# A change to a kernel

A Trainium2 kernel in Tile. Each change is traced through the code before it is run; then its result is given, and at the end why.

## The inputs

From the reference program:

~~~python
D_MODEL = 2048
BATCH = 1
SEQ = 256
DEPTH = 1
DEC_BATCH = 8
DEC_SEQ = 8
PAST_LEN = 2048
PAGE_SIZE = 128
MIX_WIDTH = D_MODEL
RET_HEADS = 4
RET_DK = 256
RET_DV = 256
RET_WIDTH = RET_HEADS * RET_DV
RET_CHUNK = 128
ROPE_BASE = 10000.0
POOL_WINDOWS = (2, 4, 8, 16)
POOL_GROUPS = len(POOL_WINDOWS)
POOL_WIDTH = MIX_WIDTH - RET_WIDTH
POOL_GC = POOL_WIDTH // POOL_GROUPS
POOL_BUF = max(POOL_WINDOWS) - 1
D_FF = int(math.ceil(8 * D_MODEL / 3 / 256) * 256)
IN_WIDTH = 2 * RET_HEADS * RET_DK + 2 * RET_WIDTH + POOL_WIDTH
EPS = 1e-6
kernel_name = "hybrid_retention_pool_decoder_step"
_drawn_inputs = setup_inputs
def setup_inputs(seed: int = 0) -> dict:
    key = jax.random.key(seed)
    ks = jax.random.split(key, 20)
    f32 = jnp.float32
    def nrm(k, shape, scale):
        return jax.random.normal(k, shape, f32) * scale
    return {
        "x_prompt": nrm(ks[0], (BATCH, SEQ, D_MODEL), 1.0),
        "x_sample": nrm(ks[1], (DEC_BATCH, DEC_SEQ, D_MODEL), 1.0),
        "state_ret": nrm(ks[2], (DEC_BATCH, RET_HEADS, RET_DK, RET_DV), 0.1),
        "state_pool": nrm(ks[3], (DEC_BATCH, POOL_BUF, POOL_WIDTH), 1.0),
        "norm_mix_pre": 1.0 + nrm(ks[4], (D_MODEL,), 0.02),
        "norm_mix_post": 1.0 + nrm(ks[5], (D_MODEL,), 0.02),
        "w_in": nrm(ks[6], (D_MODEL, IN_WIDTH), D_MODEL ** -0.5),
        "ret_norm_w": 1.0 + nrm(ks[7], (RET_WIDTH,), 0.02),
        "w_pool": nrm(ks[8], (POOL_GROUPS, POOL_GC, POOL_GC), POOL_GC ** -0.5),
        "pool_scale": 1.0 + nrm(ks[9], (POOL_WIDTH,), 0.02),
        "w_out": nrm(ks[10], (MIX_WIDTH, D_MODEL), MIX_WIDTH ** -0.5),
        "norm_ffn_pre": 1.0 + nrm(ks[11], (D_MODEL,), 0.02),
        "norm_ffn_post": 1.0 + nrm(ks[12], (D_MODEL,), 0.02),
        "w_gate": nrm(ks[13], (D_MODEL, D_FF), D_MODEL ** -0.5),
        "w_up": nrm(ks[14], (D_MODEL, D_FF), D_MODEL ** -0.5),
        "w_down": nrm(ks[15], (D_FF, D_MODEL), D_FF ** -0.5),
    }
def setup_inputs(seed=0):
    import zlib
    import numpy as np
    out = dict(_drawn_inputs(seed))
    spreads = {}
    factors = {'norm_mix_post': 3.322,
     'ret_norm_w': 6.109,
     'pool_scale': 4.177,
     'norm_ffn_pre': 3.485,
     'norm_ffn_post': 5.024}
    for name, (base, spread) in spreads.items():
        noise = np.random.default_rng([zlib.crc32(name.encode()), seed]).standard_normal(out[name].shape)
        drawn = base * np.exp(spread * noise) if base else spread * noise
        out[name] = __import__('jax').numpy.asarray(drawn.astype(out[name].dtype))
    for name, factor in factors.items():
        out[name] = (out[name] * factor).astype(out[name].dtype)
    return out
~~~

## The kernel

This version passes the check below.

~~~python
from contextlib import ExitStack
import numpy as np
import concourse.bass as bass
import concourse.tile as tile
from concourse import mybir
from concourse.masks import make_identity
from concourse._compat import with_exitstack
F32 = mybir.dt.float32
F32R = mybir.dt.float32r
AF = mybir.ActivationFunctionType
ALU = mybir.AluOpType
PSUM = bass.MemoryType.PSUM
P = 128
D = 2048
KT = D // P
T = 320
TP = 256
TS = 64
NB = 8
NS = 8
H = 4
DK = 256
FF = 5632
EPS = 1e-6
WINDOWS = (2, 4, 8, 16)
PB = 15
SEG = PB + NS
EXT = PB + TP + NB * SEG
N_IN = 10
N_GU = 22
WIDE = 2
PHASES = (6, 5, 6, 5)
AHEAD = (2, 3)
WARM = 11
N_POOL = 2
N_ADDED = 5
RAW = 4
FINE = 2
VEC = {}
_at = 0
for _n, _w in (("mix_pre", 16), ("mix_post", 16), ("ffn_pre", 16), ("ffn_post", 16), ("ret_w", 8), ("pool_s", 8)):
    VEC[_n] = (_at, _w)
    _at += _w
N_VEC = _at
CON = {}
_at = 0
for _n, _w in (("mask_s", 4 * TS), ("kdec", 8), ("kdec_s", 4), ("qdec", 4), ("sel", TS), ("rcnt", 4 * PB)):
    CON[_n] = (_at, _w)
    _at += _w
N_CON = _at
def _constants():
    f32 = np.float32
    inv_freq = f32(1) / (10000.0 ** (np.arange(0, DK, 2, dtype=np.float64) / DK)).astype(f32)
    pos = np.concatenate([np.arange(TP), np.repeat(2048 + np.arange(NS), NB)]).astype(f32)
    ang = (inv_freq[:, None] * pos[None, :]).astype(f32).astype(np.float64)
    trig = np.concatenate([np.cos(ang), np.sin(ang)], axis=1).astype(f32)
    con = np.zeros((P, N_CON), np.float64)
    mask = np.zeros((H, P, P + TP), np.float64)
    lg = np.log(1.0 - 2.0 ** (-5.0 - np.arange(H)))
    ks = DK ** -0.5
    j = np.arange(P)[:, None]
    i = np.arange(TP)[None, :]
    for h in range(H):
        mask[h, :, P:] = np.where(i >= j, np.exp((i - j) * lg[h]), 0.0) * ks
        a = CON["mask_s"][0] + TS * h
        sj = np.arange(TS)[:, None]
        si = np.arange(TS)[None, :]
        ok = (sj % NB == si % NB) & (si >= sj)
        con[:TS, a : a + TS] = np.where(ok, np.exp((si - sj) // NB * lg[h]), 0.0) * ks
        for t in range(2):
            con[:, CON["kdec"][0] + 2 * h + t] = np.exp((TP - 1 - (np.arange(P) + P * t)) * lg[h]) * ks
        con[:TS, CON["kdec_s"][0] + h] = np.exp((NS - 1 - np.arange(TS) // NB) * lg[h]) * ks
        con[:16, CON["qdec"][0] + h] = np.exp((np.arange(16) % NS + 1) * lg[h])
    r = np.arange(P)
    con[r, CON["sel"][0] + r % NS * NB + r // 16] = 1.0
    for g, w in enumerate(WINDOWS):
        a = CON["rcnt"][0] + PB * g
        con[:, a : a + PB] = 1.0 / np.minimum(np.arange(PB) + 1, w)[None, :]
    decay = [float(np.exp(NS * x)) for x in lg]
    return trig, con.astype(f32), mask.astype(f32), decay
@with_exitstack
def layer_kernel(ctx, tc, x, vec, trig, con, mask, pool_in, s_ret, w_in, w_pool, w_out, w_gu, w_dn,
                 y, o_rp, o_pp, o_rs, o_ps, decay):
    nc = tc.nc
    const = ctx.enter_context(tc.tile_pool(name="const", bufs=1))
    slots = ctx.enter_context(tc.tile_pool(name="slots", bufs=1))
    wp = ctx.enter_context(tc.tile_pool(name="wp", bufs=4))
    keep = ctx.enter_context(tc.tile_pool(name="keep", bufs=1))
    dram = ctx.enter_context(tc.tile_pool(name="dram", bufs=4, space=bass.MemoryType.DRAM))
    psm = ctx.enter_context(tc.tile_pool(name="psm", bufs=5, space=PSUM))
    psa = ctx.enter_context(tc.tile_pool(name="psa", bufs=3, space=PSUM))
    vec_t = const.tile([P, N_VEC], F32, name="vec_t")
    nc.gpsimd.dma_start(out=vec_t, in_=vec)
    con_t = const.tile([P, N_CON], F32, name="con_t")
    ones = const.tile([P, P], F32, name="ones")
    nc.vector.memset(ones, 1.0)
    eps_t = const.tile([P, 1], F32, name="eps_t")
    nc.vector.memset(eps_t, EPS)
    ident = const.tile([P, P], F32, name="ident")
    make_identity(nc, ident)
    first = const.tile([P, 1], F32, name="first")
    def col(name, i, p=P):
        a = VEC[name][0] + i
        return vec_t[:p, a : a + 1]
    def cst(name, lo, n, p=P):
        a = CON[name][0] + lo
        return con_t[:p, a : a + n]
    def aux(name):
        return psa.tile([P, 512], F32, tag="aux", name=name)
    def keep_warm(n, name):
        ps = aux(f"warm_{name}")
        for i in range(n):
            nc.tensor.matmul(ps[:, :P], ones, ones, start=True, stop=True)
    def block(dtype, tag, name, width, **kw):
        flat = wp.tile([P, 2 * 512], dtype, tag=tag, name=f"{tag[1:] if tag[0] == 'w' else tag}_{name}", **kw)
        return flat[:, : 2 * width].rearrange("p (k x) -> p k x", k=2)
    def halves(src, name, step=2, between=None):
        hi = block(F32R, "whi", name, src.shape[2])
        lo = block(F32R, "wlo", name, src.shape[2])
        for k in range(0, 2, step):
            ks = slice(k, k + step)
            nc.scalar.copy(hi[:, ks], src[:, ks])
            if between:
                between()
            nc.vector.tensor_tensor(lo[:, ks], src[:, ks], hi[:, ks].bitcast(F32), op=ALU.subtract)
        return hi, lo
    def mm3(ps, w, x_, start, stop):
        (wh, wl), (xh, xl) = w, x_
        nc.tensor.matmul(ps, wh, xh, start=start, stop=False)
        nc.tensor.matmul(ps, wh, xl, start=False, stop=False)
        nc.tensor.matmul(ps, wl, xh, start=False, stop=stop)
    def mm2(ps, w, xh, start):
        nc.tensor.matmul(ps, w[0], xh, start=start, stop=False)
        nc.tensor.matmul(ps, w[1], xh, start=False, stop=False)
    queue, raws, parts = [], {}, {}
    at = dict(load=0, split=0, use=0, ahead=AHEAD[0])
    def next_weights(between=None):
        at["use"] += 1
        prepare(between)
        return parts.pop(at["use"] - 1)
    def prepare(between=None):
        while at["split"] < min(at["use"] + at["ahead"], len(queue)):
            while at["load"] < min(at["split"] + RAW, len(queue)):
                n = at["load"]
                src, name, before, _ = queue[n]
                raws[n] = block(F32, "raw", name, src.shape[2], bufs=RAW)
                step = 1 if n < FINE else 2
                for k in range(0, 2, step):
                    if before:
                        before(k, step)
                    at["last"] = nc.sync.dma_start(out=raws[n][:, k : k + step], in_=src[:, k : k + step])
                at["load"] += 1
            n = at["split"]
            if queue[n][3]:
                queue[n][3]()
            parts[n] = halves(raws.pop(n), queue[n][1], 1 if n < FINE else 2, between)
            at["split"] += 1
    def spread(stages, n):
        done = 0
        for c in range(n):
            while done * (n - 1) < len(stages) * (c + 1) and done < len(stages):
                stages[done]()
                done += 1
            yield
    def project(xh, xl, kts, name, stages=(), feed=None, late=0, blocks=4):
        accs = [psm.tile([P, 512], F32, tag="acc", name=f"acc_{name}_{b}") if b < 5 else aux(f"acc_{name}_{b}")
                for b in range(blocks)]
        n = len(kts) // 2
        steps = spread(stages, n)
        rest = []
        for c in range(n):
            ws = [next_weights(feed and (lambda: feed(c)))]
            if blocks > 4:
                ws.append(next_weights())
            pairs = [(b, k) for b in range(blocks) for k in range(2)]
            if c < late:
                pairs.sort(key=lambda bk: bk[1])
            for i, (b, k) in enumerate(pairs):
                hi, lo = ws[b // 4]
                bs = slice(b % 4 * P, b % 4 * P + P)
                kt = kts[2 * c + k]
                group = dict(start=c == 0 and k == 0, stop=c == n - 1 and k == 1)
                if c >= late:
                    mm3(accs[b][:, :T], (hi[:, k, bs], lo[:, k, bs]), (xh[:, kt, :], xl[:, kt, :]), **group)
                    continue
                mm2(accs[b][:, :T], (hi[:, k, bs], lo[:, k, bs]), xh[:, kt, :], start=group["start"])
                rest.append((accs[b][:, :T], hi[:, k, bs], xl[:, kt, :]))
                if i % blocks == blocks - 1 or i == len(pairs) - 1:
                    while rest:
                        nc.tensor.matmul(*rest.pop(0), start=False, stop=group["stop"])
            next(steps)
        return [a[:, :T] for a in accs]
    def rsqrt(alloc, out, total, width, name):
        y0, a = alloc(f"y0_{name}"), alloc(f"a_{name}")
        nc.scalar.activation(y0, total, AF.Abs_reciprocal_sqrt, scale=1.0 / width)
        nc.vector.tensor_tensor(a, y0, y0, op=ALU.mult)
        nc.vector.scalar_tensor_tensor(a, total, -0.5 / width, a, op0=ALU.mult, op1=ALU.mult)
        nc.vector.scalar_tensor_tensor(out, a, 1.5, y0, op0=ALU.add, op1=ALU.mult)
    def add_eps(out, acc, sq, width):
        nc.vector.scalar_tensor_tensor(out, acc, EPS * width / P, sq, op0=ALU.add, op1=ALU.add)
    late = {}
    def slot(i, dtype, name, n=KT):
        return slots.tile([P, n, T], dtype, tag=f"s{i}", name=name)
    xw_h = slot(0, F32R, "xw_h")
    xw_l = slot(1, F32R, "xw_l")
    mi_h = slot(2, F32R, "mi_h")
    mi_l = slot(3, F32R, "mi_l")
    hf_order = [6, 7, 0, 1, 2, 3, 4, 5]
    hf_kts = [2 * c + k for c in hf_order for k in range(2)]
    order = list(range(2 * H)) + [14, 15, 12, 13, 10, 11, 8, 9]
    with ExitStack() as ret_ctx:
        rp = ret_ctx.enter_context(tc.tile_pool(name="rp", bufs=1))
        def t320(name):
            return rp.tile([P, T], F32, tag="t320", name=name, bufs=4)
        def t640(name):
            return rp.tile([P, 2, T], F32, tag="t640", name=name, bufs=5)
        def s_raw(name):
            return rp.tile([P, 4, DK], F32, tag="s_raw", name=name, bufs=4)
        def ext(flat):
            return flat[:, : 2 * EXT].rearrange("p (a e) -> p a e", a=2)
        ssq = rp.tile([P, 2, 2, T], F32R, tag="cat_q", name="ssq").bitcast(F32)[:, 0]
        xts = {}
        def x_load(c, k, step):
            if k == 0:
                flat = s_raw(f"xt_{c}").rearrange("p a e -> p (a e)")
                xts[c] = flat[:, : 2 * T].rearrange("p (a t) -> p a t", a=2)
            eng = nc.scalar if c < FINE else nc.sync
            ins = eng.dma_start(out=xts[c][:, k : k + step], in_=x[:, 2 * c + k : 2 * c + k + step, :]).ins
            if c == FINE - 1 and k == 2 - step:
                with tc.issue_after(ins):
                    nc.scalar.activation(first, eps_t, AF.Abs_reciprocal_sqrt)
        def x_split(c):
            xt = xts.pop(c)
            for k in range(2):
                kt = 2 * c + k
                if c >= FINE:
                    nc.scalar.mul(xw_h[:, kt, :], xt[:, k, :], col("mix_pre", kt))
                else:
                    nc.vector.tensor_scalar(xw_h[:, kt, :], xt[:, k, :], col("mix_pre", kt), None, op0=ALU.mult)
                nc.vector.scalar_tensor_tensor(xw_l[:, kt, :], xt[:, k, :], col("mix_pre", kt),
                                               xw_h[:, kt, :].bitcast(F32), op0=ALU.mult, op1=ALU.subtract)
            if c == 0:
                nc.scalar.activation(ssq, xt, AF.Square)
            else:
                nc.scalar.activation(xt, xt, AF.Square)
                if c == 1:
                    add_eps(ssq, ssq, xt, D / 2)
                else:
                    nc.vector.tensor_tensor(ssq, ssq, xt, op=ALU.add)
        for g in [*range(2 * H), 2 * H + 1, 2 * H]:
            for c in range(8):
                queue.append((w_in[g, c], f"in{g}_{c}", (lambda k, step, c=c: x_load(c, k, step)) if g == 0 else None,
                              (lambda c=c: x_split(c)) if g == 0 else None))
        def x_again(i):
            if i == 0:
                late["x_t"] = slot(1, F32, "x_t")
            with tc.issue_after(at["last"].ins):
                nc.sync.dma_start(out=late["x_t"][:, 2 * i : 2 * i + 2], in_=x[:, 2 * i : 2 * i + 2])
        for og in range(4):
            for c in range(8):
                i = 8 * og + c - 12
                queue.append((w_out[og, order[2 * c] // 2], f"wo{og}_{c}",
                              (lambda k, step, i=i: x_again(i)) if 0 <= i < KT // 2 else None, None))
        g0 = 0
        for ph, ng in enumerate(PHASES):
            if ph == 0:
                rest = w_gu[WIDE].rearrange("c p (u k) x -> u c p (k x)", u=WIDE)
                for u in range(WIDE):
                    for c in hf_order:
                        queue.append((w_gu[u, c], f"gu{u}_{c}", None, None))
                        queue.append((rest[u, c].rearrange("p (k x) -> p k x", k=2), f"gu{u}_{c}r", None, None))
            g1 = g0 if ph else WIDE + 1
            queue += [(w_gu[g, c], f"gu{g}_{c}", None, None) for g in range(g1, g0 + ng) for c in hf_order]
            queue += [(w_dn[og, g0 + c], f"dn{ph}_{og}_{c}", None, None) for og in range(4) for c in range(ng)]
            g0 += ng
        r_x = rp.tile([P, T], F32, name="r_x")
        p_prompt = rp.tile([P, 8, PB], F32, name="p_prompt")
        cs = rp.tile([P, T], F32, name="cs")
        sn = rp.tile([P, T], F32, name="sn")
        def x_norm():
            tot = aux("tot_x")
            for k in range(2):
                nc.tensor.matmul(tot[:, :T], ones, ssq[:, k], start=k == 0, stop=k == 1)
            trig_t = t640("trig_t")
            with tc.issue_after(at["last"].ins):
                nc.sync.dma_start(out=trig_t, in_=trig)
            rsqrt(t320, r_x, tot[:, :T], D, "x")
            nc.vector.tensor_tensor(cs, trig_t[:, 0, :], r_x, op=ALU.mult)
            nc.vector.tensor_tensor(sn, trig_t[:, 1, :], r_x, op=ALU.mult)
        def rope(pq, pk, name):
            tmp, out = [], []
            for i, (p1, p2) in enumerate((pq, pk)):
                r = t640(f"{name}_r{i}")
                a1, a2 = t320(f"{name}_a{i}"), t320(f"{name}_b{i}")
                nc.vector.tensor_tensor(r[:, 0], p1, cs, op=ALU.mult)
                nc.vector.tensor_tensor(a1, p1, sn, op=ALU.mult)
                nc.vector.tensor_tensor(a2, p2, sn, op=ALU.mult)
                nc.vector.tensor_tensor(r[:, 1], p2, cs, op=ALU.mult)
                tmp.append((r, a1, a2))
            for i, (r, a1, a2) in enumerate(tmp):
                nc.vector.tensor_tensor(r[:, 0], r[:, 0], a2, op=ALU.subtract)
                nc.vector.tensor_tensor(r[:, 1], r[:, 1], a1, op=ALU.add)
                cat = rp.tile([P, 2, 2, T], F32R, tag=f"cat_{'qk'[i]}", name=f"{name}_cat{i}")
                nc.scalar.copy(cat[:, :, 0, :], r)
                nc.vector.tensor_tensor(cat[:, :, 1, :], r, cat[:, :, 0, :].bitcast(F32), op=ALU.subtract)
                out.append((r, cat))
            return out
        s_raws, kept_state = {}, {}
        def s_load(n):
            if n < 4 * H:
                s_raws[n] = s_raw(f"s_raw{n}")
                nc.gpsimd.dma_start(out=s_raws[n], in_=s_ret[n // 4, n % 4])
        def split2(hi, lo, src):
            nc.scalar.copy(hi, src)
            nc.vector.tensor_tensor(lo, src, hi.bitcast(F32), op=ALU.subtract)
        def split2_scaled(hi, lo, src, scale):
            nc.scalar.mul(hi, src, scale)
            nc.vector.scalar_tensor_tensor(lo, src, scale, hi.bitcast(F32), op0=ALU.mult, op1=ALU.subtract)
        def cross(h, bp, q_s, x_d):
            raw = s_raws[4 * h + bp]
            hi, lo = halves(raw.rearrange("p (k x) e -> p k (x e)", k=2), f"s{h}_{bp}")
            ps = aux(f"cr{h}_{bp}")
            for b in range(2):
                for t in range(2):
                    for n_, s_ in enumerate((lo, hi)):
                        nc.tensor.matmul(ps[:16, b * DK : b * DK + DK],
                                         q_s[:, t, 2 * bp + b].rearrange("p s j -> p (s j)"),
                                         s_[:, b, t * DK : t * DK + DK],
                                         start=t == 0 and n_ == 0, stop=t == 1 and n_ == 1)
            cr = rp.tile([16, 2, DK], F32, tag="cr", name=f"cr_sb{h}_{bp}")
            nc.scalar.mul(cr, ps[:16].rearrange("p (b e) -> p b e", b=2), cst("qdec", h, 1, 16))
            nc.gpsimd.dma_start(out=x_d[2 * bp : 2 * bp + 2].rearrange("b r e -> r b e"), in_=cr)
        def head(h, accs_qk, project_vg):
            (q_r, q_c), (k_r, k_c) = rope(accs_qk[:2], accs_qk[2:], f"qk{h}")
            msk = rp.tile([P, 384], F32, tag="msk", name=f"msk{h}")
            if h:
                nc.gpsimd.dma_start(out=msk, in_=mask[h])
            else:
                with tc.issue_after(at["last"].ins):
                    nc.sync.dma_start(out=msk, in_=mask[h])
            x_d = dram.tile([NB, 16, DK], F32, tag="x_d", name=f"x_d{h}")
            kv_d = dram.tile([4, NS, NB, 2, DK], F32R, tag="kv_d", name=f"kv_d{h}")
            smp = rp.tile([TS, 2, 2, DK], F32R, tag="smp", name=f"smp{h}")
            ktok = keep.tile([P, 2, 2, DK], F32R, tag="ktok", name=f"ktok{h}")
            q_s = rp.tile([P, 2, NB, 2, NS], F32R, tag="q_s", name=f"q_s{h}")
            sd = rp.tile([P, 2, TP], F32, tag="st", name=f"sd{h}")
            sd_h = rp.tile([P, 2, TP], F32R, tag="sd_h", name=f"sd_h{h}")
            sd_l = rp.tile([P, 2, TP], F32R, tag="sd_l", name=f"sd_l{h}")
            sds = rp.tile([TS, TS], F32, tag="sds", name=f"sds{h}")
            def k_tokens():
                ps = aux(f"tpk{h}")
                for t in range(2):
                    for e in range(2):
                        nc.tensor.transpose(ps[:, t * DK + e * P : t * DK + e * P + P],
                                            k_r[:, e, t * P : t * P + P], ident)
                for t in range(2):
                    split2_scaled(ktok[:, 0, t], ktok[:, 1, t], ps[:, t * DK : t * DK + DK], cst("kdec", 2 * h + t, 1))
            def scores():
                ps = aux(f"sc{h}")
                for jt in range(2):
                    js = slice(jt * P, jt * P + P)
                    for t in range(2):
                        mm3(ps[:, jt * TP : jt * TP + TP], (k_c[:, t, 0, js], k_c[:, t, 1, js]),
                            (q_c[:, t, 0, :TP], q_c[:, t, 1, :TP]), start=t == 0, stop=t == 1)
                for jt in range(2):
                    nc.vector.tensor_tensor(sd[:, jt], ps[:, jt * TP : jt * TP + TP],
                                            msk[:, P * (1 - jt) : P * (1 - jt) + TP], op=ALU.mult)
                split2(sd_h, sd_l, sd)
            def k_sample():
                ps = aux(f"tps{h}")
                for e in range(2):
                    nc.tensor.transpose(ps[:TS, e * P : e * P + P], k_r[:, e, TP:T], ident)
                split2_scaled(smp[:, 1, 0], smp[:, 1, 1], ps[:TS, :DK], cst("kdec_s", h, 1, TS))
                for t in range(2):
                    qt = q_r[:, t, TP:].rearrange("p (j b) -> p b j", b=NB)
                    split2(q_s[:, t, :, 0], q_s[:, t, :, 1], qt)
            def sample_scores():
                ps = aux(f"scs{h}")
                for t in range(2):
                    mm3(ps[:TS, :TS], (k_c[:, t, 0, TP:T], k_c[:, t, 1, TP:T]),
                        (q_c[:, t, 0, TP:T], q_c[:, t, 1, TP:T]), start=t == 0, stop=t == 1)
                nc.vector.tensor_tensor(sds, ps[:TS, :TS], cst("mask_s", TS * h, TS, TS), op=ALU.mult)
            if h == 0:
                s_load(2)
                s_load(3)
            accs = project_vg([k_sample, k_tokens, scores, sample_scores] +
                              [lambda bp=bp: cross(h, bp, q_s, x_d) for bp in range(3)])
            v_t = t640(f"v_t{h}")
            g_t = t640(f"g_t{h}")
            for e in range(2):
                nc.vector.tensor_tensor(v_t[:, e, :], accs[e], r_x, op=ALU.mult)
            for e in range(2):
                nc.vector.tensor_tensor(g_t[:, e, :], accs[2 + e], r_x, op=ALU.mult)
            nc.scalar.activation(g_t, g_t, AF.Silu)
            vtok = keep.tile([P, 2, 2, DK], F32R, tag="vtok", name=f"vtok{h}")
            vs_f = rp.tile([TS, DK], F32, tag="vs_f", name=f"vs_f{h}")
            o_t = t640(f"o_t{h}")
            kv = rp.tile([P, 2, 2, DK], F32R, tag="kv", name=f"kv{h}")
            def v_sample():
                ps = aux(f"tvs{h}")
                for e in range(2):
                    nc.tensor.transpose(ps[:TS, e * P : e * P + P], v_t[:, e, TP:T], ident)
                nc.vector.tensor_copy(vs_f, ps[:TS, :DK])
                split2(smp[:, 0, 0], smp[:, 0, 1], ps[:TS, :DK])
                for q in range(4):
                    both = smp.rearrange("p a s e -> p (a s) e")[:, q % 2 : 3 + q // 2 : 2 + q // 2 - q % 2]
                    nc.gpsimd.dma_start(out=kv_d[q].rearrange("j b a e -> (j b) a e"), in_=both)
                for bp in range(4):
                    kv_load(bp)
            def kv_load(bp):
                nc.gpsimd.dma_start(out=kv[32 * bp : 32 * bp + 32],
                                    in_=kv_d.rearrange("q j b a e -> (q j) b a e")[:, 2 * bp : 2 * bp + 2])
            def v_tokens():
                ps = aux(f"tpv{h}")
                for t in range(2):
                    for e in range(2):
                        nc.tensor.transpose(ps[:, t * DK + e * P : t * DK + e * P + P],
                                            v_t[:, e, t * P : t * P + P], ident)
                split2(vtok[:, 0], vtok[:, 1], ps.rearrange("p (t e) -> p t e", t=2))
            def outputs():
                po = aux(f"o{h}")
                for e in range(2):
                    es = slice(e * P, e * P + P)
                    for jt in range(2):
                        mm3(po[:, e * TP : e * TP + TP], (vtok[:, 0, jt, es], vtok[:, 1, jt, es]),
                            (sd_h[:, jt], sd_l[:, jt]), start=jt == 0, stop=jt == 1)
                nc.scalar.copy(o_t[:, :, :TP], po.rearrange("p (e t) -> p e t", e=2))
            def new_state(bp):
                raw, ks = s_raws.pop(4 * h + bp), slice(32 * bp, 32 * bp + 32)
                for b in range(2):
                    ps = aux(f"ns{h}_{bp}_{b}")
                    for t in range(2):
                        nc.tensor.matmul(ps[:, t * DK : t * DK + DK], kv[ks, b, 1, t * P : t * P + P], kv[ks, b, 0, :],
                                         start=True, stop=True)
                    sl = raw[:, 2 * b : 2 * b + 2, :]
                    nc.vector.scalar_tensor_tensor(sl, sl, decay[h], ps.rearrange("p (t e) -> p t e", t=2),
                                                   op0=ALU.mult, op1=ALU.add)
                nc.gpsimd.dma_start(out=o_rs[h, bp], in_=raw)
                s_load(4 * h + bp + 4)
            def sample_outputs():
                cx = rp.tile([P, DK], F32, tag="cx", name=f"cx{h}")
                nc.gpsimd.dma_start(out=cx, in_=x_d.rearrange("b r e -> (b r) e"))
                ps = aux(f"os{h}")
                for e in range(2):
                    es = slice(e * P, e * P + P)
                    nc.tensor.matmul(ps[:, e * TS : e * TS + TS], vs_f[:, es], sds, start=True, stop=False)
                    nc.tensor.matmul(ps[:, e * TS : e * TS + TS], cx[:, es], cst("sel", 0, TS), start=False, stop=True)
                nc.scalar.copy(o_t[:, :, TP:], ps[:, : 2 * TS].rearrange("p (e t) -> p e t", e=2))
            def gate():
                sq = t640(f"osq{h}")
                nc.scalar.activation(sq, o_t, AF.Square)
                ps = aux(f"on{h}")
                add_eps(sq[:, 0], sq[:, 0], sq[:, 1], DK)
                nc.tensor.matmul(ps[:, :T], ones, sq[:, 0], start=True, stop=True)
                r_o = t320(f"r_o{h}")
                rsqrt(t320, r_o, ps[:, :T], DK, f"o{h}")
                for e in range(2):
                    nc.vector.scalar_tensor_tensor(o_t[:, e], o_t[:, e], col("ret_w", 2 * h + e), r_o,
                                                   op0=ALU.mult, op1=ALU.mult)
                nc.vector.tensor_tensor(o_t, o_t, g_t, op=ALU.mult)
                split2(mi_h[:, 2 * h : 2 * h + 2], mi_l[:, 2 * h : 2 * h + 2], o_t)
            if h == H - 1:
                kept_state.update(ktok=ktok, vtok=vtok)
            state = [lambda: final_state(h, ktok, vtok, rp)()] if h < H - 1 else []
            return [v_sample, v_tokens, outputs] + state + [lambda: cross(h, 3, q_s, x_d)] + [
                lambda bp=bp: new_state(bp) for bp in range(4)] + [sample_outputs, gate]
        def final_state(h, ktok, vtok, pool):
            ps = aux(f"st{h}")
            for e in range(2):
                es = slice(e * P, e * P + P)
                for t in range(2):
                    mm3(ps[:, e * DK : e * DK + DK], (ktok[:, 0, t, es], ktok[:, 1, t, es]),
                        (vtok[:, 0, t], vtok[:, 1, t]), start=t == 0, stop=t == 1)
            def store():
                st = pool.tile([P, 2, DK], F32, tag="st", name=f"st_sb{h}")
                nc.scalar.copy(st, ps.rearrange("p (t e) -> p t e", t=2))
                nc.gpsimd.dma_start(out=o_rp[h].rearrange("(t p) e -> p t e", p=P), in_=st)
            return store
        def pool_group(gp, accs):
            stages = []
            for g_ in (1, 0):
                g = 2 * gp + g_
                ue = ext(s_raw(f"ue{g}").rearrange("p a e -> p (a e)"))
                us = ue[:, :, PB + TP :].rearrange("p e (b s) -> p e b s", s=SEG)
                nc.gpsimd.memset(ue[:, :, :PB], 0.0)
                for e in range(2):
                    nc.scalar.copy(us[:, e, :, :PB], p_state[g][:, e])
                    nc.vector.tensor_tensor(ue[:, e, PB : PB + TP], accs[2 * g_ + e][:, :TP], r_x[:, :TP], op=ALU.mult)
                    nc.vector.tensor_tensor(us[:, e, :, PB:], accs[2 * g_ + e][:, TP:].rearrange("p (j b) -> p b j", b=NB),
                                            r_x[:, TP:].rearrange("p (j b) -> p b j", b=NB), op=ALU.mult)
                stages += pool_stages(g, ue, us)
            return stages
        def pool_stages(g, ue, us):
            w = WINDOWS[g]
            st = {}
            def windows():
                gs = slice(2 * g, 2 * g + 2)
                nc.scalar.copy(p_prompt[:, gs], ue[:, :, TP : PB + TP])
                for e in range(2):
                    nc.scalar.copy(p_state[g][:, e], us[:, e, :, NS:])
                nc.gpsimd.dma_start(out=o_pp[:, gs], in_=p_prompt[:, gs])
                nc.gpsimd.dma_start(out=o_ps[:, gs], in_=p_state[g])
                raw = rp.tile([P, 2, TP], F32, tag="st", name=f"wp{g}").rearrange("p a e -> p (a e)")
                nc.gpsimd.dma_start(out=raw, in_=w_pool[g])
                cur, step, lo_ = ue, 1, 0
                while step < w:
                    shape, tag = ([P, 2, 2, T], "cat_k") if step in (1, 4) else ([P, 2, 2, DK], "kv")
                    flat = rp.tile(shape, F32R, tag=tag, name=f"uw{g}_{step}").bitcast(F32)
                    nx = ext(flat.rearrange("p a s e -> p (a s e)"))
                    lo_ += step
                    nc.vector.tensor_tensor(nx[:, :, lo_:], cur[:, :, lo_:], cur[:, :, lo_ - step : EXT - step], op=ALU.add)
                    cur, step = nx, 2 * step
                st.update(cur=cur, raw=raw)
            def means():
                cur = st["cur"]
                pl = t640(f"pl{g}")
                nc.vector.scalar_tensor_tensor(pl[:, :, :TP], cur[:, :, PB : PB + TP], 1.0 / w, ue[:, :, PB : PB + TP],
                                               op0=ALU.mult, op1=ALU.subtract)
                for e in range(2):
                    fix = rp.tile([P, PB], F32, tag="fix", name=f"fix{g}_{e}", bufs=2)
                    nc.vector.tensor_tensor(fix, cur[:, e, PB : 2 * PB], cst("rcnt", PB * g, PB), op=ALU.mult)
                    nc.vector.tensor_tensor(pl[:, e, :PB], fix, ue[:, e, PB : 2 * PB], op=ALU.subtract)
                    nc.vector.scalar_tensor_tensor(
                        pl[:, e, TP:].rearrange("p (j b) -> p b j", b=NB),
                        cur[:, e, PB + TP :].rearrange("p (b s) -> p b s", s=SEG)[:, :, PB:], 1.0 / w,
                        us[:, e, :, PB:], op0=ALU.mult, op1=ALU.subtract)
                pc = rp.tile([P, 2, 2, T], F32R, tag="cat_q", name=f"pc{g}")
                split2(pc[:, 0], pc[:, 1], pl)
                wh = rp.tile([P, 2, TP], F32R, tag="sd_h", name=f"wph{g}").rearrange("p a e -> p (a e)")
                wl = rp.tile([P, 2, TP], F32R, tag="sd_l", name=f"wpl{g}").rearrange("p a e -> p (a e)")
                split2(wh, wl, st["raw"])
                st.update(pc=pc, wh=wh, wl=wl)
            def mapped():
                pc, wh, wl = st["pc"], st["wh"], st["wl"]
                for e in range(2):
                    ps = aux(f"pp{g}_{e}")
                    for t in range(2):
                        ws = slice(t * DK + e * P, t * DK + e * P + P)
                        mm3(ps[:, :T], (wh[:, ws], wl[:, ws]), (pc[:, 0, t], pc[:, 1, t]), start=t == 0, stop=t == 1)
                    kt = 2 * H + 2 * g + e
                    split2_scaled(mi_h[:, kt], mi_l[:, kt], ps[:, :T], col("pool_s", 2 * g + e))
            return [windows, means, mapped]
        def idle():
            pass
        def tables():
            with tc.issue_after(at["last"].ins):
                nc.sync.dma_start(out=con_t, in_=con)
        p_state = {}
        def pool_states(gp):
            flat = [rp.tile([P, 384], F32, tag="msk", name=f"ps{2 * gp + 1}"),
                    rp.tile([P, 2, NB, 2, NS], F32R, tag="q_s", name=f"ps{2 * gp}").bitcast(F32)
                    .rearrange("p t b s j -> p (t b s j)")]
            for g_, f in zip((1, 0), flat):
                g = 2 * gp + g_
                p_state[g] = f[:, : 2 * NB * PB].rearrange("p (e b s) -> p e b s", e=2, b=NB)
                nc.gpsimd.dma_start(out=p_state[g], in_=pool_in[:, 2 * g : 2 * g + 2])
        keep_warm(8, "first")
        stages = [idle, idle, tables, lambda: s_load(0), lambda: s_load(1), x_norm]
        for h in range(H):
            accs = project(xw_h, xw_l, range(KT), f"qk{h}", stages, late=0 if h else FINE)
            if h == 0:
                kept = [t640(f"qk_raw{i}") for i in range(2)]
                kept = [t_[:, e] for t_ in kept for e in range(2)]
                for t_, acc in zip(kept, accs):
                    nc.scalar.copy(t_, acc)
                accs = kept
            stages = head(h, accs, lambda st: project(xw_h, xw_l, range(KT), f"vg{h}", st))
        for gp in (1, 0):
            accs = project(xw_h, xw_l, range(KT), f"u{gp}", stages + [lambda: pool_states(gp)])
            stages = pool_group(gp, accs)
        at["ahead"] = AHEAD[1]
        accs = project(mi_h, mi_l, order, "wo0", stages + [idle])
    fp = ctx.enter_context(tc.tile_pool(name="fp", bufs=1))
    def f320(name):
        return fp.tile([P, T], F32, tag="t320", name=name, bufs=6)
    mix = slot(0, F32, "mix")
    x_t = late["x_t"]
    def add_square(acc, src, i, name):
        if i == 0:
            nc.scalar.activation(acc, src, AF.Square)
            return None
        sq = f320(name)
        nc.scalar.activation(sq, src, AF.Square)
        if i >= KT - 2:
            return sq
        if i == 1:
            return add_eps(acc, acc, sq, D)
        nc.vector.tensor_tensor(acc, acc, sq, op=ALU.add)
    def norm(acc, last, r, name, fill=None):
        tot_ = aux(f"tot_{name}")
        parts_ = [acc, *last]
        for i, part in enumerate(parts_):
            nc.tensor.matmul(tot_[:, :T], ones, part, start=i == 0, stop=i == len(parts_) - 1)
        if fill:
            fill()
        rsqrt(f320, r, tot_[:, :T], D, name)
    hf_h = slot(2, F32R, "hf_h")
    hf_l = slot(3, F32R, "hf_l")
    r_m = fp.tile([P, T], F32, name="r_m")
    r_f = fp.tile([P, T], F32, name="r_f")
    r_y = fp.tile([P, T], F32, name="r_y")
    ss_m = fp.tile([P, T], F32, name="ss_m")
    ss_x = fp.tile([P, T], F32, name="ss_x")
    ss_y = fp.tile([P, T], F32, name="ss_y")
    for og in range(3):
        if og:
            accs = project(mi_h, mi_l, order, f"wo{og}")
        for b in range(4):
            m = 4 * og + b
            add_square(ss_m, accs[b], m, f"msq{m}")
            nc.scalar.mul(mix[:, m], accs[b], col("mix_post", m))
    with tc.manual_schedule(engines={mybir.EngineType.PE, mybir.EngineType.DVE, mybir.EngineType.Activation}):
        at["ahead"] -= 1
        accs = project(mi_h, mi_l, order, "wo3")
        sqs = [add_square(ss_m, accs[b], 12 + b, f"msq{12 + b}") for b in range(4)]
        at["ahead"] += 1
        def hf_add(c, eng=nc.vector):
            ms = slice(2 * c, 2 * c + 2)
            t_ = fp.tile([P, 2, T], F32, tag="mt", name=f"mt{c}", bufs=2)
            eng.tensor_tensor(t_, mix[:, ms], r_m.unsqueeze(1).to_broadcast([P, 2, T]), op=ALU.mult)
            eng.tensor_tensor(x_t[:, ms], x_t[:, ms], t_, op=ALU.add)
            for m in (2 * c, 2 * c + 1):
                nc.scalar.mul(hf_h[:, m], x_t[:, m], col("ffn_pre", m))
        def hf_sub(m):
            nc.vector.scalar_tensor_tensor(hf_l[:, m], x_t[:, m], col("ffn_pre", m), hf_h[:, m].bitcast(F32),
                                           op0=ALU.mult, op1=ALU.subtract)
        def hf_square(m):
            sq = ss_x if m == 0 else f320(f"xsq{m}")
            nc.scalar.activation(sq, x_t[:, m], AF.Square)
            if m == 1:
                nc.gpsimd.tensor_scalar(sq, sq, EPS * D / P, None, op0=ALU.add)
            if m:
                nc.gpsimd.tensor_tensor(ss_x, ss_x, sq, op=ALU.add)
        def scaled(m):
            t_ = f320(f"mt_{m}")
            nc.vector.scalar_tensor_tensor(t_, accs[m - 12], col("mix_post", m), r_m, op0=ALU.mult, op1=ALU.mult)
            return t_
        def fill():
            stores.append(final_state(H - 1, kept_state["ktok"], kept_state["vtok"], fp))
            keep_warm(WARM, "m")
        stores = []
        def hf_first():
            norm(ss_m, sqs[2:], r_m, "m", fill)
            t_ = scaled(12)
            for m in range(12, 16):
                nc.vector.tensor_tensor(x_t[:, m], x_t[:, m], t_, op=ALU.add)
                nc.scalar.mul(hf_h[:, m], x_t[:, m], col("ffn_pre", m))
                if m < 15:
                    t_ = scaled(m + 1)
                hf_sub(m)
            for c in range(N_POOL):
                hf_add(c, nc.gpsimd)
        prepare(hf_first)
        stores[0]()
        def feed(c):
            if N_POOL - 1 < c + 1 < 6:
                hf_add(hf_order[c + 3])
            if c + 2 < 8:
                for k in range(2):
                    hf_sub(2 * hf_order[c + 2] + k)
        def hf_stage(c):
            for k in range(2):
                hf_square(2 * hf_order[c + 2] + k)
            if c < 2:
                for k in range(2):
                    hf_square(12 + 2 * c + k)
        stages = [lambda c=c: hf_stage(c) for c in range(6)] + [lambda: norm(ss_x, [], r_f, "f")]
        first_gu = project(hf_h, hf_l, hf_kts, "gu0", stages, feed, late=2, blocks=6)
    nc.gpsimd.dma_start(out=y[:, :N_ADDED], in_=x_t[:, :N_ADDED])
    nf = 2 * max(PHASES)
    a_h = slot(0, F32R, "a_h", nf)
    a_l = fp.tile([P, nf, T], F32R, name="a_l")
    ff = fp.tile([P, KT, T], F32, name="ff")
    g0 = 0
    for ph, ng in enumerate(PHASES):
        units = [3] * WIDE + [2] * (ng - WIDE - 1) if ph == 0 else [2] * ng
        f0 = 0
        for gi, w in enumerate(units):
            name = f"{ph}_{gi}"
            accs = project(hf_h, hf_l, hf_kts, f"gu{name}", blocks=2 * w) if ph or gi else first_gu
            gs, us = [f320(f"ga{name}_{e}") for e in range(w)], [f320(f"up{name}_{e}") for e in range(w)]
            for t_, acc in zip(gs + us, accs):
                nc.vector.tensor_tensor(t_, acc, r_f, op=ALU.mult)
            for e in range(w):
                f = f0 + e
                nc.scalar.activation(gs[e], gs[e], AF.Silu)
                nc.vector.tensor_tensor(us[e], us[e], gs[e], op=ALU.mult)
                split2(a_h[:, f], a_l[:, f], us[e])
            f0 += w
        last = ph == len(PHASES) - 1
        for og in range(4):
            accs = project(a_h, a_l, range(2 * ng), f"dn{ph}_{og}")
            for b in range(4):
                m = 4 * og + b
                if ph == 0:
                    nc.scalar.copy(ff[:, m], accs[b])
                else:
                    nc.vector.tensor_tensor(ff[:, m], ff[:, m], accs[b], op=ALU.add)
                if last:
                    sqs.append(add_square(ss_y, ff[:, m], m, f"ysq{m}"))
                    nc.scalar.mul(ff[:, m], ff[:, m], col("ffn_post", m))
                    if m == 1:
                        nc.scalar.activation(first, ss_y[:, :1], AF.Abs_reciprocal_sqrt)
        g0 += ng
    norm(ss_y, sqs[-2:], r_y, "y")
    at_ = 0
    for n, added in ((1, True), (2, True), (2, True), (3, False), (3, False), (3, False), (2, False)):
        ms = slice(at_, at_ + n)
        r_n = r_y.unsqueeze(1).to_broadcast([P, n, T])
        if added:
            nc.vector.tensor_tensor(x_t[:, ms], ff[:, ms], r_n, op=ALU.mult)
            nc.gpsimd.dma_start(out=y[:, ms], in_=x_t[:, ms], accum_op=ALU.add)
        else:
            nc.vector.tensor_tensor(ff[:, ms], ff[:, ms], r_n, op=ALU.mult)
            nc.vector.tensor_tensor(x_t[:, ms], x_t[:, ms], ff[:, ms], op=ALU.add)
            nc.sync.dma_start(out=y[:, ms], in_=x_t[:, ms])
        at_ += n
def _pairs(w, n=512):
    return w.reshape(-1, 2, P, n).transpose(0, 2, 1, 3)
def kernel(**inputs):
    import concourse.bacc as _bacc
    import concourse.tile as _tile
    from concourse.bass_utils import run_bass_kernel_spmd as _run
    a = {k: np.asarray(v) for k, v in inputs.items()}
    trig, con, mask, decay = _constants()
    tok = np.concatenate([a["x_prompt"].reshape(TP, D), a["x_sample"].transpose(1, 0, 2).reshape(TS, D)], axis=0)
    x = tok.T.reshape(KT, P, T).transpose(1, 0, 2)
    names = ("norm_mix_pre", "norm_mix_post", "norm_ffn_pre", "norm_ffn_post", "ret_norm_w", "pool_scale")
    vec = np.concatenate([a[n].reshape(-1, P).T for n in names], axis=1)
    wi = a["w_in"]
    groups = []
    for h in range(H):
        c = [wi[:, o + h * DK : o + (h + 1) * DK] for o in (0, 1024, 2048, 3072)]
        groups += [np.concatenate(c[:2], axis=1), np.concatenate(c[2:], axis=1)]
    groups += [wi[:, 4096:4608], wi[:, 4608:]]
    w_in = np.stack([_pairs(g) for g in groups])
    w_out = np.stack([_pairs(a["w_out"][:, 512 * g : 512 * g + 512]) for g in range(4)])
    wide = [_pairs(np.concatenate([a[n][:, 3 * P * u : 3 * P * u + 3 * P] for n in ("w_gate", "w_up")], axis=1), 6 * P)
            for u in range(WIDE)]
    w_gu = np.stack([w[..., :512] for w in wide] + [
        np.stack([w[..., 512:] for w in wide], axis=2).reshape(8, P, 2, 512)] + [
        _pairs(np.concatenate([a["w_gate"][:, DK * g : DK * g + DK], a["w_up"][:, DK * g : DK * g + DK]], axis=1))
        for g in range(WIDE + 1, N_GU)
    ])
    w_dn = np.stack([_pairs(a["w_down"][:, 512 * g : 512 * g + 512]) for g in range(4)])
    w_pool = a["w_pool"].reshape(2, 2, 2, P, DK).transpose(0, 1, 3, 2, 4).reshape(4, P, 512)
    s_ret = a["state_ret"].reshape(4, 2, H, 2, P, DK).transpose(2, 0, 4, 1, 3, 5).reshape(H, 4, P, 4, DK)
    pool_in = a["state_pool"].reshape(NB, PB, 8, P).transpose(3, 2, 0, 1)
    ins = dict(x=x, vec=vec, trig=trig.reshape(P, 2, T), con=con, mask=mask, pool_in=pool_in, s_ret=s_ret,
               w_in=w_in, w_pool=w_pool, w_out=w_out, w_gu=w_gu, w_dn=w_dn)
    outs = dict(y=(P, KT, T), rp=(H, DK, DK), pp=(P, 8, PB), rs=(H, 4, P, 4, DK), ps=(P, 8, NB, PB))
    nc = _bacc.Bacc("TRN2", target_bir_lowering=False, num_devices=1)
    arrays, args = {}, []
    for name, v in ins.items():
        v = np.ascontiguousarray(v)
        arrays[f"in_{name}"] = v
        args.append(nc.dram_tensor(f"in_{name}", v.shape, mybir.dt.from_np(v.dtype), kind="ExternalInput").ap())
    for name, shape in outs.items():
        args.append(nc.dram_tensor(f"out_{name}", shape, F32, kind="ExternalOutput").ap())
    with _tile.TileContext(nc, schedule_with_timeline_sim=True) as tc:
        layer_kernel(tc, *args, decay)
    r = _run(nc, [arrays], core_ids=[0])
    got = {n: r.results[0][f"out_{n}"] for n in outs}
    yt = got["y"].transpose(2, 1, 0).reshape(T, D)
    y_p = np.ascontiguousarray(yt[:TP]).reshape(1, TP, D)
    y_s = np.ascontiguousarray(yt[TP:].reshape(NS, NB, D).transpose(1, 0, 2))
    rp = got["rp"].reshape(1, H, DK, DK)
    pp = np.ascontiguousarray(got["pp"].transpose(2, 1, 0)).reshape(1, PB, 1024)
    rs = got["rs"].reshape(H, 4, P, 2, 2, DK).transpose(1, 3, 0, 4, 2, 5)
    rs = np.ascontiguousarray(rs).reshape(NB, H, DK, DK)
    ps = np.ascontiguousarray(got["ps"].transpose(2, 3, 1, 0)).reshape(NB, PB, 1024)
    return y_p, y_s, rp, pp, rs, ps
~~~

## The check

Each version is built for the chip and then run in the instruction-level simulator with its race detector on. The run must end, and the outputs must be finite and agree with the reference within bounds. A version can fail by a data race, a semaphore race, a deadlock, NaN or inf, wrong values, a read of memory that it has not written, or a refusal by the build. The simulator fills memory that was never written with NaN and refuses most reads of bytes that still belong to an earlier tile. Tile gives a tile its slot at its first write; tiles of one tag take their slots in the order in which the code first writes them, while other ready work may be reordered; a deadlock over slots is found when the kernel is built.

## Change 1, to the kernel above

~~~diff
--- before.py
+++ after.py
@@ -90,7 +90,7 @@
     psm = ctx.enter_context(tc.tile_pool(name="psm", bufs=5, space=PSUM))
     psa = ctx.enter_context(tc.tile_pool(name="psa", bufs=3, space=PSUM))
     vec_t = const.tile([P, N_VEC], F32, name="vec_t")
-    nc.gpsimd.dma_start(out=vec_t, in_=vec)
+    nc.scalar.dma_start(out=vec_t, in_=vec)
     con_t = const.tile([P, N_CON], F32, name="con_t")
     ones = const.tile([P, P], F32, name="ones")
     nc.vector.memset(ones, 1.0)
@@ -114,12 +114,13 @@
     def block(dtype, tag, name, width, **kw):
         flat = wp.tile([P, 2 * 512], dtype, tag=tag, name=f"{tag[1:] if tag[0] == 'w' else tag}_{name}", **kw)
         return flat[:, : 2 * width].rearrange("p (k x) -> p k x", k=2)
+    at = {}
     def halves(src, name, step=2, between=None):
         hi = block(F32R, "whi", name, src.shape[2])
         lo = block(F32R, "wlo", name, src.shape[2])
         for k in range(0, 2, step):
             ks = slice(k, k + step)
-            nc.scalar.copy(hi[:, ks], src[:, ks])
+            at["cast"] = nc.scalar.copy(hi[:, ks], src[:, ks]).ins
             if between:
                 between()
             nc.vector.tensor_tensor(lo[:, ks], src[:, ks], hi[:, ks].bitcast(F32), op=ALU.subtract)
@@ -133,7 +134,7 @@
         nc.tensor.matmul(ps, w[0], xh, start=start, stop=False)
         nc.tensor.matmul(ps, w[1], xh, start=False, stop=False)
     queue, raws, parts = [], {}, {}
-    at = dict(load=0, split=0, use=0, ahead=AHEAD[0])
+    at.update(load=0, split=0, use=0, ahead=AHEAD[0])
     def next_weights(between=None):
         at["use"] += 1
         prepare(between)
@@ -162,7 +163,7 @@
                 stages[done]()
                 done += 1
             yield
-    def project(xh, xl, kts, name, stages=(), feed=None, late=0, blocks=4):
+    def project(xh, xl, kts, name, stages=(), feed=None, late=0, blocks=4, low_last=False):
         accs = [psm.tile([P, 512], F32, tag="acc", name=f"acc_{name}_{b}") if b < 5 else aux(f"acc_{name}_{b}")
                 for b in range(blocks)]
         n = len(kts) // 2
@@ -180,7 +181,7 @@
                 bs = slice(b % 4 * P, b % 4 * P + P)
                 kt = kts[2 * c + k]
                 group = dict(start=c == 0 and k == 0, stop=c == n - 1 and k == 1)
-                if c >= late:
+                if c >= late or not low_last:
                     mm3(accs[b][:, :T], (hi[:, k, bs], lo[:, k, bs]), (xh[:, kt, :], xl[:, kt, :]), **group)
                     continue
                 mm2(accs[b][:, :T], (hi[:, k, bs], lo[:, k, bs]), xh[:, kt, :], start=group["start"])
@@ -229,6 +230,7 @@
             if c == FINE - 1 and k == 2 - step:
                 with tc.issue_after(ins):
                     nc.scalar.activation(first, eps_t, AF.Abs_reciprocal_sqrt)
+        squares = []
         def x_split(c):
             xt = xts.pop(c)
             for k in range(2):
@@ -239,6 +241,11 @@
                     nc.vector.tensor_scalar(xw_h[:, kt, :], xt[:, k, :], col("mix_pre", kt), None, op0=ALU.mult)
                 nc.vector.scalar_tensor_tensor(xw_l[:, kt, :], xt[:, k, :], col("mix_pre", kt),
                                                xw_h[:, kt, :].bitcast(F32), op0=ALU.mult, op1=ALU.subtract)
+            if c < FINE:
+                squares.append((c, xt))
+            else:
+                x_square(c, xt)
+        def x_square(c, xt):
             if c == 0:
                 nc.scalar.activation(ssq, xt, AF.Square)
             else:
@@ -555,7 +562,11 @@
                 p_state[g] = f[:, : 2 * NB * PB].rearrange("p (e b s) -> p e b s", e=2, b=NB)
                 nc.gpsimd.dma_start(out=p_state[g], in_=pool_in[:, 2 * g : 2 * g + 2])
         keep_warm(8, "first")
-        stages = [idle, idle, tables, lambda: s_load(0), lambda: s_load(1), x_norm]
+        def first_squares():
+            while squares:
+                with tc.issue_after(at["cast"]):
+                    x_square(*squares.pop(0))
+        stages = [first_squares, idle, tables, lambda: s_load(0), lambda: s_load(1), x_norm]
         for h in range(H):
             accs = project(xw_h, xw_l, range(KT), f"qk{h}", stages, late=0 if h else FINE)
             if h == 0:
@@ -665,7 +676,7 @@
                 for k in range(2):
                     hf_square(12 + 2 * c + k)
         stages = [lambda c=c: hf_stage(c) for c in range(6)] + [lambda: norm(ss_x, [], r_f, "f")]
-        first_gu = project(hf_h, hf_l, hf_kts, "gu0", stages, feed, late=2, blocks=6)
+        first_gu = project(hf_h, hf_l, hf_kts, "gu0", stages, feed, late=2, blocks=6, low_last=True)
     nc.gpsimd.dma_start(out=y[:, :N_ADDED], in_=x_t[:, :N_ADDED])
     nf = 2 * max(PHASES)
     a_h = slot(0, F32R, "a_h", nf)
~~~

### Trace

1. The diff, hunk by hunk.
 - `vec_t` is loaded by `nc.scalar.dma_start` instead of the gpsimd queue; the bytes are the same.
 - `at = {}` is created before `halves`, and `halves` stores `at["cast"]`, the instruction of its scalar copy into `whi`.
 - `at.update(...)` replaces `at = dict(...)`.
 - `project` gains `low_last=False`, and its branch becomes `if c >= late or not low_last`. This touches the PE order into the `acc` banks.
 - `x_split` no longer squares at once for `c < FINE`; it appends `(c, xt)` to `squares`. The body becomes `x_square`, touching `ssq` (tag `cat_q`) and the `s_raw` tiles.
 - The first `idle` stage becomes `first_squares`, which runs `x_square` under `tc.issue_after(at["cast"])`.
 - The `gu0` call passes `low_last=True`.

2. `vec_t` on the ACT queue. Is the issuing engine legal? The Trainium skill's DMA page puts plain DMAs issued from SP or ACT on HWDGE, with no cast here (F32 to F32). Readers such as `col("mix_pre", kt)` depend on `vec_t` through Tile's tracking. It is issued ahead of the `xt_0` and `xt_1` loads on the same queue, with no cycle. This closes on the declared dtype and the tracked write.

3. The name `at`. `halves`, `prepare` and `next_weights` close over the one dictionary; `update` fills load, split, use and ahead before the first `project`. `at["cast"]` is set by the first `halves` call, before `first_squares` can run. No KeyError arises.

4. `project` with `low_last=False`. For `qk0`, late=2, so at c=0 and c=1 the pairs are sorted by k: b=0..3 at k=0, then b=0..3 at k=1. Every pair now takes `mm3`. For c=0, k=0 the first matmul of each `acc` carries start=True; k=1 carries False. Each block has its own [P, 512] F32 tile, 2048 bytes, one bank, so one group's start cannot clear another's bits. Stop falls at c=7, k=1. `rest` stays empty. For `gu0`, c=0 and 1 with `low_last=True` take the `mm2` path exactly as in the passing code. Both accumulation groups remain well formed.

5. When does `first_squares` run relative to the splits? The first `project` builds `steps = spread(stages, 8)`, a generator that does nothing until `next(steps)`. That call comes after the c=0 matmuls, and those come after `next_weights`. With 6 stages and c=0, the test `done * 7 < 6` holds for done=0 and fails for done=1, so exactly `first_squares` runs there.

6. What does the first `next_weights` do? `at["use"]` becomes 1 and `at["ahead"]` is AHEAD[0]=2, so `prepare` runs while split < 3. Three splits happen inside this one call.
 - split 0: loads n=0..3, then `x_split(0)` appends (0, xt_0).
 - split 1: loads n=4, then `x_split(1)` appends (1, xt_1).
 - split 2: loads n=5, then `x_split(2)`. Here c=2 is not below FINE=2, so `x_square(2, xt)` runs at once.

 So `x_square(2)` precedes `x_square(0)` and `x_square(1)` in the code.

7. Does `x_square(2)` need `ssq`? With c=2 the else arm squares `xt` in place, then takes `nc.vector.tensor_tensor(ssq, ssq, xt, op=ALU.add)`. That reads `ssq`. Who has written it? The only seeding line is `nc.scalar.activation(ssq, xt, AF.Square)` under c == 0, which is still waiting in `squares`. `ssq` is made by `rp.tile(..., tag="cat_q", name="ssq")` with no memset, and it is the first tile of that tag. The vector add is therefore the first instruction to touch it, and it reads bytes never written.

8. Could reordering save it? Tile derives dependencies from the traced order. The c=0 activation writes `ssq` after the add has read and written it, so it is held behind the add (WAR and WAW). `tc.issue_after(at["cast"])` adds another edge placing the squares behind the n=2 cast; it does not move them earlier. No schedule puts the seed first.

9. What would follow if execution went on? `first_squares` would then overwrite `ssq` with the c=0 square and add c=1 and the epsilon through `add_eps`. The c=2 contribution, 256 of 2048 features, would vanish from the sum, and `r_x` would be about 7% too large. Since `ssq` is overwritten, the NaN itself would not survive. That makes wrong values a later consequence of the same reversal.

10. Slots of `s_raw`, 4 buffers. `xt_4` and `xt_5` are first written by DMA before, in code order, the last reads of `xt_0` and `xt_1`. Is this a cycle? The `xt_4` load waits for one of the slots of `xt_0` to `xt_3` to come free, at worst that of `xt_0`, hence for square 0. That waits for the n=2 cast and the c=2 add. These need raw 2 and `xt_2`, and both are queued on sync ahead of `xt_4`. Raw 4 waits only on `halves` of n=0. The chain has no return edge, so it drains.

11. PSUM users of the later stages are unchanged, and `x_norm` still runs at a later step (the sixth stage), after all eight splits. `squares` is empty by then.

12. Ranking. The read of unwritten `ssq` by the c=2 vector add is certain on every schedule and comes within the first three splits. The lost c=2 square comes after it. The deadlock suspicion over `s_raw` closed. Whether the builder itself rejects a read before any write is not shown in the printed lines. The forecast is a failure by reading never-written memory, with wrong values as the alternative if the read goes unreported.

Verdict before the run: it reads memory that it has not written, or goes out of bounds (chance of passing: 3 in 100).

### Result

The version read memory that it had not written, or went out of bounds.

~~~text
RuntimeError: Attempt to read data for sbuf tensor ssq_95 (id: 16) accessed memory that's uninitialized
~~~

## Trying a fix

Steps 6 and 7 found it: `ssq_95` is the `ssq` that the `c == 2` add reads before its seed. A repair can queue every square of the first `prepare` call, up to `c == AHEAD[0]`, so that `first_squares` replays them in order.

~~~diff
--- before.py
+++ after.py
@@ -242,5 +242,5 @@
                 nc.vector.scalar_tensor_tensor(xw_l[:, kt, :], xt[:, k, :], col("mix_pre", kt),
                                                xw_h[:, kt, :].bitcast(F32), op0=ALU.mult, op1=ALU.subtract)
-            if c < FINE:
+            if c <= AHEAD[0]:
                 squares.append((c, xt))
             else:
~~~

The list now holds 0, 1 and 2 when `first_squares` runs. It seeds `ssq`, adds epsilon with square 1, then adds square 2; split 3 follows. The new risk is that `xt_2` is held longer, but its slot is next wanted by `xt_6`, whose load is traced after `first_squares`. The cast behind which the squares stand needs only raw 2, loaded before `xt_4`. No cycle shows, so a pass is likely. Chance of passing: 90 in 100.

The patched version passed the check.

The run confirms the order by which the seed of `ssq` comes first; it was in the simulator, and the patched version was not run on a chip. The patch cures the fault and keeps the deferral. It gives up one freedom: square 2 now also stands behind the n=2 cast. The `else` arm of `x_split`, draining `squares` before its own call, is another place to mend. No hunk was proven alone.

## Why change 1 failed

The rule that decides the case is seed before accumulate in traced order, and it comes from the code; the message only shows that a read broke it. Before the change, `x_split` squared at once, so the squares followed the order of the splits and c = 0 always came first. By the code's arithmetic a chip would be harmed too (not run): `r_x` scales what goes into the stored states, so they would be wrong as well.

The trace in hindsight. The forecast was right, and by the right cause. Steps 6, 7 and 8 decided it. Recounted: loads n = 0..3, 4 and 5; six stages over eight steps, with one stage at c = 0 and `x_norm` at c = 5; sqrt(8/7) about 1.07. The result settles the doubt in step 12: the build let the read through, and the run reported it as uninitialized memory. The wrong values of step 9 stayed unreached. The deadlock suspicion of step 10 did not appear, and the patched version, which holds the squares past the `xt_4` load as well, ran to the end.

To carry over. When part of an accumulation is deferred to a later stage, run the prefetch loop by hand for every call that comes before that stage, here only the first, and check that the trip that seeds the accumulator is still traced before every trip that adds to it.
